# A change to a kernel

A Trainium2 kernel in Tile. Each change is traced through the code before it is run; then its result is given, and at the end why.

## The inputs

From the reference program:

~~~python
D_MODEL = 1024
BATCH = 1
SEQ = 256
DEPTH = 1
N_META = 16
NORM_EPS = 1e-6
HG_HEADS = 8
HG_DK = D_MODEL // HG_HEADS
HG_DV = D_MODEL // HG_HEADS
HG_WIDTH = HG_HEADS * HG_DK
HG_CHUNK = 16
MLA_HEADS = 8
QK_NOPE = 128
QK_ROPE = 64
V_HEAD = 128
Q_LORA = 256
KV_LORA = 256
ROPE_THETA = 10000.0
ATTN_BLOCK = 128
FFN_HIDDEN = ((8 * D_MODEL + 3 * 256 - 1) // (3 * 256)) * 256
IN_SIZES = (HG_WIDTH, HG_WIDTH, HG_WIDTH, HG_WIDTH,
            Q_LORA, KV_LORA, QK_ROPE,
            D_MODEL, D_MODEL)
IN_COLS = sum(IN_SIZES)
DEPTH_2 = 2
D_MIX = D_MODEL
D_CONV = D_MIX // 2
CONV_WIDTH = 31
N_HEADS = 8
HEAD_DIM = 64
D_ATTN = N_HEADS * HEAD_DIM
N_IDX_HEADS = 8
IDX_DIM = 64
TOPK_MAX = 256
Q_BLOCK = 64
POS_BLOCK = 128
LN_EPS = 1e-5
IDX_SCALE = IDX_DIM ** -0.5
IDX_W_SCALE = N_IDX_HEADS ** -0.5
DEEPNORM_ALPHA = (2.0 * DEPTH_2) ** 0.25
DEEPNORM_BETA = (8.0 * DEPTH_2) ** -0.25
D_IN = sum(IN_SIZES_2)
_drawn_inputs = setup_inputs
def setup_inputs(seed=0):
    out = dict(first_inputs(seed))
    for name, value in second_inputs(seed + 1).items():
        if name != "x":
            out[name + "_2"] = value
    return out
def setup_inputs(seed=0):
    import zlib
    import numpy as np
    out = dict(_drawn_inputs(seed))
    spreads = {}
    factors = {'b_gate': 6.228,
     'lb_logits': 2.87,
     'q_a_norm_g': 4.014,
     'kv_a_norm_g': 3.595,
     'ffn_post_g': 2.691,
     'conv_b_2': 8.0,
     'conv_ln_g_2': 8.0,
     'conv_ln_b_2': 8.0,
     'post_ln_g_2': 3.706,
     'post_ln_b_2': 4.009}
    for name, (base, spread) in spreads.items():
        noise = np.random.default_rng([zlib.crc32(name.encode()), seed]).standard_normal(out[name].shape)
        drawn = base * np.exp(spread * noise) if base else spread * noise
        out[name] = __import__('jax').numpy.asarray(drawn.astype(out[name].dtype))
    for name, factor in factors.items():
        out[name] = (out[name] * factor).astype(out[name].dtype)
    return out
~~~

## The kernel

This version passes the check below.

~~~python
import math
from contextlib import ExitStack
import numpy as np
import concourse.bass as bass
import concourse.tile as tile
from concourse import mybir
from concourse._compat import with_exitstack
F32 = mybir.dt.float32
F32R = mybir.dt.float32r
BF16 = mybir.dt.bfloat16
I32 = mybir.dt.int32
AF = mybir.ActivationFunctionType
ALU = mybir.AluOpType
AX = mybir.AxisListType
PSUM = bass.MemoryType.PSUM
P = 128
D = 1024
KD = D // P
NM = 16
S = 256
L = NM + S
NH = 8
FH = 2816
KF = FH // P
DIN2 = 4168
CW = 31
PADW = CW - 1
UW = PADW + L + 2
NDVE = 2
ORDER = [4,6,0,2]
TOPK = min(256, L // 4)
EPS = 1e-6
LN_EPS = 1e-5
ALPHA = 4.0 ** 0.25
NEG = -1e30
MARK = -3.4e38
BIGV = 3.0e38
W1 = NM + P
XC = ((NM, P), (NM + P, P))
C_ID = 0
C_B1 = C_ID + 128
C_B2 = C_B1 + W1
C_COS = C_B2 + L
C_SIN = C_COS + L
C_HM = C_SIN + L
C_BM = C_HM + 8
C_DL = C_BM + 16
C_END = C_DL + 32
LEVELS = (0, 1, 2, 4, 8, 16)
PR = {}
_r = 0
for _n, _c in (("mix_pre", 8), ("lb", 16), ("b_gate", 16), ("hg_norm", 1), ("qa", 2), ("kva", 2), ("ffn_pre", 8),
               ("conv_b", 8), ("ln_g", 8), ("ln_b", 8), ("post_g", 16), ("post_b", 16)):
    PR[_n] = _r
    _r += _c
NPR = _r
PARAMS = (("mix_pre", "mix_pre_g"), ("lb", "lb_logits"), ("b_gate", "b_gate"), ("hg_norm", "hg_norm_g"),
          ("qa", "q_a_norm_g"), ("kva", "kv_a_norm_g"), ("ffn_pre", "ffn_pre_g"), ("conv_b", "conv_b_2"),
          ("ln_g", "conv_ln_g_2"), ("ln_b", "conv_ln_b_2"), ("post_g", "post_ln_g_2"), ("post_b", "post_ln_b_2"))
C_CW = NPR
C_WV = C_CW + 2 * 4 * CW
C_PRM = C_WV + 2 * P
def weight_plan():
    def by_cols(name, layer, starts, width=P):
        return [(name, layer, ((c, c + width),), 0, KD) for c in starts]
    def by_rows(name, layer, kt):
        return [(name, layer, ((hf * 512, hf * 512 + 512),), k, 2) for hf in range(2) for k in range(0, kt, 2)]
    p = by_cols("w_in", 0, list(range(0, 4608, P)) + list(range(4672, 6720, P))) + by_cols("w_in", 0, [4608], 64)
    p += [("w_kv_b", 0, ((512 * i, 512 * i + 512),), 0, 2) for i in range(4)]
    for i in range(4):
        c = 384 * i
        p.append(("w_q_b", 0, ((c, c + P), (c + 192, c + 320), (c + P, c + 192), (c + 320, c + 384)), 0, 2))
    p += by_cols("w_hg_o", 0, range(0, D, P)) + by_cols("w_mla_o", 0, range(0, D, P)) + by_rows("w_out", 0, KD)
    p += by_cols("w_ffn_in", 0, range(0, 2 * FH, P)) + by_rows("w_ffn_out", 0, KF)
    for l in range(2):
        p += by_cols("w_in_2", l, range(0, 4096, P)) + by_cols("w_in_2", l, [4096], 72) + by_rows("w_out_2", l, KD)
    return p
def chunk_size(ch):
    return P * ch[4] * sum(b - a for a, b in ch[2])
def pack_weights(inputs):
    parts = []
    for name, layer, cols, k0, kn in weight_plan():
        w = inputs[name][layer][k0 * P:(k0 + kn) * P]
        w = np.concatenate([w[:, a:b] for a, b in cols], axis=1) if len(cols) > 1 else w[:, cols[0][0]:cols[0][1]]
        parts.append(w.reshape(kn, P, -1).transpose(1, 0, 2).reshape(-1))
    return np.concatenate(parts)
def pack_params(inputs):
    cols = [inputs[src].reshape(-1, P).T for _, src in PARAMS]
    cv = inputs["conv_w_2"]
    cols.append(cv.reshape(2, 4 * CW, P).transpose(2, 0, 1).reshape(P, -1))
    pad = np.concatenate([cv, np.zeros((2, 1, 512), cv.dtype)], axis=1)
    cols.append(pad.reshape(2, 8, 4, 4, 4, 32).transpose(2, 5, 0, 3, 4, 1).reshape(P, -1))
    return np.ascontiguousarray(np.concatenate(cols, axis=1))
def const_tables():
    c = np.zeros((P, C_END), np.float32)
    c[:, C_ID:C_ID + P] = np.eye(P, dtype=np.float32)
    q = np.arange(P)[:, None]
    c[:, C_B1:C_B1 + W1] = np.where(np.arange(W1)[None] <= q + NM, 0.0, NEG)
    c[:, C_B2:C_B2 + L] = np.where(np.arange(L)[None] <= q + W1, 0.0, NEG)
    inv = np.float32(1.0) / (np.float32(10000.0) ** (np.arange(0, 64, 2, dtype=np.float32) / np.float32(64)))
    ang = np.arange(L, dtype=np.float32)[None, :] * inv[:, None].astype(np.float32)
    co, si = np.cos(ang), np.sin(ang)
    for b in range(4):
        c[32 * b:32 * b + 32, C_COS:C_COS + L] = co
        c[32 * b:32 * b + 32, C_SIN:C_SIN + L] = si if b % 2 else -si
    c[:, C_HM:C_HM + 8] = (q // 16 == np.arange(8)[None]).astype(np.float32)
    c[:16, C_BM:C_BM + 16] = np.where(np.arange(16)[None] <= np.arange(16)[:, None], 0.0, NEG)
    c[:, C_DL:C_DL + 32] = (q % 32 == np.arange(32)[None]).astype(np.float32)
    m = np.zeros((P, len(LEVELS), P), np.int32)
    s, t = np.arange(P)[:, None], np.arange(P)[None]
    for i, h in enumerate(LEVELS):
        if h == 0:
            m[:, i] = s == t
        else:
            m[:, i] = (s // (2 * h) == t // (2 * h)) & (s % (2 * h) < h) & (t % (2 * h) >= h)
    return c, m
@with_exitstack
def tile_two_blocks(ctx, tc, a, out, dbg=None):
    nc = tc.nc
    V, A, G, T = nc.vector, nc.scalar, nc.gpsimd, nc.tensor
    cp = ctx.enter_context(tc.tile_pool(name="cp", bufs=1))
    sp = ctx.enter_context(tc.tile_pool(name="sp", bufs=1))
    wp = ctx.enter_context(tc.tile_pool(name="wp", bufs=3))
    tp = ctx.enter_context(tc.tile_pool(name="tp", bufs=2))
    sm = ctx.enter_context(tc.tile_pool(name="sm", bufs=2))
    dp = ctx.enter_context(tc.tile_pool(name="dp", bufs=2, space=bass.MemoryType.DRAM))
    pa = ctx.enter_context(tc.tile_pool(name="pa", bufs=4, space=PSUM))
    pm = ctx.enter_context(tc.tile_pool(name="pm", bufs=4, space=PSUM))
    def big(tag, shape, dt=F32, name=None):
        return sp.tile(shape, dt, tag=tag, name=name or tag)
    def tmp(shape, tag, dt=F32, bufs=None, name=None):
        return tp.tile(shape, dt, tag=tag, name=name or tag, bufs=bufs)
    def psa(name="acc"):
        return pa.tile([P, 512], F32, tag="acc", name=name)
    def psm(name="mis"):
        return pm.tile([P, 512], F32, tag="mis", name=name)
    def dump(name, ap):
        if dbg and name in dbg:
            nc.sync.dma_start(dbg[name], ap)
    xtok = big("s2", [P, 2, D], name="xtok")
    xv = a["x"][0].rearrange("(c p) d -> p c d", p=P)
    mtok = big("s5", [NM, 2, D], name="mtok")
    idt = cp.tile([P, P], F32, name="idt")
    for c in range(2):
        nc.sync.dma_start(xtok[:, c], xv[:, c])
    nc.sync.dma_start(mtok[:, 0], a["meta_tokens"])
    nc.sync.dma_start(idt, a["cst"][:, C_ID:C_ID + P])
    prm = cp.tile([P, C_PRM], F32, name="prm")
    nc.sync.dma_start(prm[:, :NPR], a["prm"][:, :NPR])
    def par(key, i=0, n=1):
        return prm[:, PR[key] + i:PR[key] + i + n]
    ident = idt
    ones = cp.tile([P, 1], F32, name="ones")
    V.memset(ones, 1.0)
    onesln = cp.tile([P, P], F32, name="onesln")
    V.memset(onesln, 1.0 / 512)
    wrm = cp.tile([P, 1], F32, name="wrm")
    A.activation(wrm, ones, AF.Tanh)
    mhalf = cp.tile([P, 8], F32, name="mhalf")
    G.memset(mhalf, -0.5)
    def rsqrt(x, n):
        y = sm.tile([P, 8], F32, tag="rsq", name="rsq", bufs=4)
        G.tensor_tensor(y[:, :n], x, mhalf[:, :n], op=ALU.pow)
        return y
    def spans(N):
        return [(o, min(P, N - o)) for o in range(0, N, P)]
    def col_sums(acc, N):
        ps = psm("cols")
        for c, (o, n) in enumerate(spans(N)):
            T.matmul(ps[:n, c:c + 1], lhsT=acc[:, o:o + n], rhs=ones[:, 0:1], start=True, stop=True)
        return ps
    def affine_cols(ps, N, mul, add):
        x = sm.tile([P, 4], F32, tag="rsx", name="rsx")
        nfull = N // P
        V.tensor_scalar(x[:, :nfull], ps[:, :nfull], mul, add, op0=ALU.mult, op1=ALU.add)
        nt = nfull
        if N % P:
            V.memset(x[:, nfull:nfull + 1], 1.0)
            V.tensor_scalar(x[:N % P, nfull:nfull + 1], ps[:N % P, nfull:nfull + 1], mul, add, op0=ALU.mult, op1=ALU.add)
            nt += 1
        return x[:, :nt], nt
    def bcast(r, N):
        pr = psm("rb")
        for c, (o, n) in enumerate(spans(N)):
            T.matmul(pr[:, o:o + n], lhsT=r[:n, c:c + 1].broadcast_to([n, P]), rhs=ident[:n, :n], start=True, stop=True)
        return pr
    def rstd_b(acc, N, dim, eps):
        x, nt = affine_cols(col_sums(acc, N), N, 1.0 / dim, eps)
        return bcast(rsqrt(x, nt), N)
    def sumsq_init(acc, src, N):
        A.activation(acc[:, :N], src, AF.Square)
    def sumsq_add(acc, src, N):
        sq = tmp([P, L], "sq")
        A.activation(sq[:, :N], src, AF.Square)
        V.tensor_tensor(acc[:, :N], acc[:, :N], sq[:, :N], op=ALU.add)
    def split(H, Lo, src, scale=None):
        if scale is None:
            A.activation(H, src, AF.Copy)
            V.tensor_tensor(Lo, src, H.bitcast(F32), op=ALU.subtract)
        else:
            A.activation(H, src, AF.Copy, scale=scale)
            V.scalar_tensor_tensor(Lo, src, scale, H.bitcast(F32), op0=ALU.mult, op1=ALU.subtract)
    offs, o = {}, 0
    for ch in weight_plan():
        offs[ch[0], ch[1], ch[2][0][0], ch[3]] = (o, ch)
        o += chunk_size(ch)
    def load_w(name, layer, c0, k0=0):
        o, ch = offs[name, layer, c0, k0]
        n, kt = chunk_size(ch) // P, ch[4]
        raw = wp.tile([P, 1024], F32, tag="wr", name="wr")
        H = wp.tile([P, 1024], F32R, tag="wh", name="wh")
        Lo = wp.tile([P, 1024], F32R, tag="wl", name="wl")
        nc.sync.dma_start(raw[:, :n], a["wpk"][o:o + P * n].rearrange("(p n) -> p n", p=P))
        A.activation(H[:, :n], raw[:, :n], AF.Copy)
        V.tensor_tensor(Lo[:, :n], raw[:, :n], H[:, :n].bitcast(F32), op=ALU.subtract)
        return (H[:, :n].rearrange("p (k m) -> p k m", k=kt), Lo[:, :n].rearrange("p (k m) -> p k m", k=kt))
    def mm3(ps, w, x, start, stop):
        (wH, wL), (xH, xL) = w, x
        T.matmul(ps, lhsT=wH, rhs=xH, start=start, stop=False)
        T.matmul(ps, lhsT=wH, rhs=xL, start=False, stop=False)
        T.matmul(ps, lhsT=wL, rhs=xH, start=False, stop=stop)
    def gemm_tile(w, c0, mc, xk, N):
        ps = psa()
        kt = len(xk)
        H, Lo = load_w(*w, c0)
        for k in range(kt):
            mm3(ps[:mc, :N], (H[:, k], Lo[:, k]), xk[k], k == 0, k == kt - 1)
        return ps[:mc, :N]
    def ktiles(H, Lo, kt, c0, c1):
        return [(H[:, k, c0:c1], Lo[:, k, c0:c1]) for k in range(kt)]
    def mean_sq(src, acc, dim):
        jk = big("s8", [P, D], name="jk")
        A.activation(jk[:src.shape[0], :src.shape[-1]], src, AF.Square, scale=dim ** -0.5, accum_out=acc)
    ms = sm.tile([P, 4], F32, name="ms1")
    V.memset(ms, 1.0)
    xn = big("s10", [P, 2, D], name="xn")
    mn = big("s11", [NM, D], name="mn")
    mean_sq(xtok[:, 0], ms[:, 0:1], D)
    jk1 = big("s9", [P, D], name="jk1")
    V.scalar_tensor_tensor(jk1, xtok[:, 1], 1.0 / D, xtok[:, 1], op0=ALU.mult, op1=ALU.mult, accum_out=ms[:, 1:2])
    mean_sq(mtok[:, 0], ms[:NM, 2:3], D)
    V.tensor_scalar(ms[:, :3], ms[:, :3], EPS, None, op0=ALU.add)
    rx = rsqrt(ms[:, :3], 3)
    V.tensor_scalar(xn[:, 0], xtok[:, 0], rx[:, 0:1], None, op0=ALU.mult)
    A.activation(xn[:, 1], xtok[:, 1], AF.Copy, scale=rx[:, 1:2])
    V.tensor_scalar(mn, mtok[:, 0], rx[:NM, 2:3], None, op0=ALU.mult)
    uH = big("s0", [P, KD, L], F32R, name="uH")
    uL = big("s1", [P, KD, L], F32R, name="uL")
    for k in range(KD):
        pt = psm()
        T.transpose(pt[:, :NM], mn[:, k * P:k * P + P], ident[:NM, :NM])
        for c, (o, n) in enumerate(XC):
            T.transpose(pt[:, o:o + n], xn[:, c, k * P:k * P + P], ident)
        split(uH[:, k], uL[:, k], pt[:, :L], par("mix_pre", k))
    cst = cp.tile([P, C_END - C_COS], F32, name="cst")
    cb32 = big("s12", [P, W1 + L], name="cb32")
    cosT = cst[:, C_COS - C_COS:C_COS - C_COS + L]
    sinT = cst[:, C_SIN - C_COS:C_SIN - C_COS + L]
    hm = cst[:, C_HM - C_COS:C_HM - C_COS + 8]
    biasm = cst[:16, C_BM - C_COS:C_BM - C_COS + 16]
    delta = cst[:, C_DL - C_COS:C_DL - C_COS + 32]
    cw = prm[:, C_CW:C_WV].rearrange("p (l t) -> p l t", l=2)
    wv = prm[:, C_WV:].rearrange("p (l j x) -> p l j x", l=2, j=4)
    lb = cp.tile([P, 6, 8], F32, name="lb")
    V.tensor_tensor(lb[:, 0], par("lb", 0, 8), par("lb", 8, 8), op=ALU.max)
    for i in range(2):
        V.tensor_tensor(lb[:, 1 + i], par("lb", 8 * i, 8), lb[:, 0], op=ALU.subtract)
        A.activation(lb[:, 1 + i], lb[:, 1 + i], AF.Exp)
    V.tensor_tensor(lb[:, 0], lb[:, 1], lb[:, 2], op=ALU.add)
    V.reciprocal(lb[:, 0], lb[:, 0])
    V.tensor_tensor(lb[:, 1], lb[:, 1], lb[:, 0], op=ALU.mult)
    c1, c0, c1h, nc1h = lb[:, 2], lb[:, 3], lb[:, 4], lb[:, 5]
    V.tensor_scalar(c1, lb[:, 1], -0.5, 0.5, op0=ALU.mult, op1=ALU.add)
    V.tensor_tensor(c0, lb[:, 1], c1, op=ALU.add)
    V.tensor_scalar(c1h, c1, 0.5, None, op0=ALU.mult)
    V.tensor_scalar(nc1h, c1, -0.5, None, op0=ALU.mult)
    hbg = cp.tile([P, 16], F32, name="hbg")
    V.tensor_scalar(hbg, par("b_gate", 0, 16), 0.5, None, op0=ALU.mult)
    gnh = cp.tile([P, 1], F32, name="gnh")
    V.tensor_scalar(gnh, par("hg_norm"), 0.5, None, op0=ALU.mult)
    win = ("w_in", 0)
    u_all = ktiles(uH, uL, KD, 0, L)
    u_x = ktiles(uH, uL, KD, NM, L)
    def tanh_of(ps, N, bias=0.0):
        t = tmp([P, L], "th", bufs=2)
        A.activation(t[:, :N], ps, AF.Tanh, scale=0.5, bias=bias)
        return t[:, :N]
    f = big("s3", [P, NH, L], name="f")
    Kd = big("s4", [P, NH, L], name="Kd")
    Qd = big("s5", [P, NH, S], name="Qd")
    for h in range(NH):
        ps = gemm_tile(win, 1024 + h * P, P, u_all, L)
        t = tanh_of(ps, L)
        V.tensor_scalar(f[:, h], t, c1[:, h:h + 1], c0[:, h:h + 1], op0=ALU.mult, op1=ALU.add)
        V.tensor_scalar(Kd[:, h], t, nc1h[:, h:h + 1], c1h[:, h:h + 1], op0=ALU.mult, op1=ALU.add)
    for h in range(NH):
        ps = gemm_tile(win, h * P, P, u_x, S)
        t = tanh_of(ps, S)
        V.scalar_tensor_tensor(Qd[:, h], t, 1.0, ps, op0=ALU.add, op1=ALU.mult)
    msk = big("s6", [P, len(LEVELS), P], I32, name="msk")
    nc.sync.dma_start(cst, a["cst"][:, C_COS:])
    nc.sync.dma_start(mtok[:, 1], a["meta_tokens_2"])
    nc.sync.dma_start(msk, a["msk"])
    nc.sync.dma_start(cb32, a["cst"][:, C_B1:C_COS])
    nc.sync.dma_start(prm[:, NPR:], a["prm"][:, NPR:])
    V.tensor_scalar(prm[:, C_CW:], prm[:, C_CW:], 0.5, None, op0=ALU.mult)
    identb = cp.tile([P, P], BF16, name="identb")
    V.tensor_copy(identb, ident)
    cbias = cp.tile([P, W1 + L], BF16, name="cbias")
    V.tensor_copy(cbias, cb32)
    bias1, bias2 = cbias[:, :W1], cbias[:, W1:]
    m2T = cp.tile([P, KD, NM], F32, name="m2T")
    pt = psm("m2")
    for k in range(KD):
        T.transpose(pt[:, k * NM:k * NM + NM], mtok[:, 1, k * P:k * P + P], ident[:NM, :NM])
    A.copy(m2T, pt[:, :KD * NM].rearrange("p (k t) -> p k t", k=KD))
    dump("f", f)
    dump("K0", Kd)
    dump("Q0", Qd)
    Am = big("s8", [P, 2, NH, P], name="Amat")
    G.memset(Am, 0.0)
    Kmz = big("kmz", [P, 1152], name="Kmz")
    G.memset(Kmz, 0.0)
    def level_mm(h, g):
        for c in range(2):
            ps = psm("lev")
            for j in range(4):
                hd = 4 * g + j
                T.matmul(ps[:, j * P:j * P + P], lhsT=Kd[:, hd, NM + c * P:NM + c * P + P],
                         rhs=Qd[:, hd, c * P:c * P + P], start=True, stop=True)
            dst = Am[:, c, 4 * g:4 * g + 4]
            pv = ps.rearrange("p (h t) -> p h t", h=4)
            if h < 32:
                i = LEVELS.index(h)
                V.copy_predicated(dst, msk[:, i].unsqueeze(1).broadcast_to([P, 4, P]), pv)
            else:
                for b in range(P // (2 * h)):
                    s0 = 2 * h * b
                    A.copy(dst[s0:s0 + h, :, s0 + h:s0 + 2 * h], pv[s0:s0 + h, :, s0 + h:s0 + 2 * h])
    def q_update(g, h, tot, off):
        gs = slice(4 * g, 4 * g + 4)
        nb = S // (2 * h)
        qv = Qd[:, gs].rearrange("p h (b two s) -> p h b two s", two=2, s=h)[:, :, :, 1]
        tv = tot[:, gs, off:off + 2 * nb].rearrange("p h (b two) -> p h b two", two=2)[:, :, :, 0]
        if h == 1:
            qv = qv[:, :, :, 0]
            V.tensor_tensor(qv, qv, tv, op=ALU.mult)
        else:
            V.tensor_tensor(qv, qv, tv.unsqueeze(3).broadcast_to([P, 4, nb, h]), op=ALU.mult)
    tots = {1: f}
    for g in range(2):
        level_mm(0, g)
    for g in range(2):
        gs = slice(4 * g, 4 * g + 4)
        V.tensor_tensor(Qd[:, gs], Qd[:, gs], f[:, gs, NM:], op=ALU.mult)
    h = 1
    while h <= 64:
        for g in range(2):
            level_mm(h, g)
        tot = tots[h]
        n = tot.shape[2]
        off = NM // h if h <= 16 else 0
        nt = big("hv0" if h == 1 else f"tot{2 * h}", [P, NH, n // 2 if h <= 8 else S // (2 * h)], name=f"tot{2 * h}")
        tots[2 * h] = nt
        for g in range(2):
            gs = slice(4 * g, 4 * g + 4)
            if h <= 8:
                nb = L // (2 * h)
                kv = Kd[:, gs].rearrange("p h (b two s) -> p h b two s", two=2, s=h)[:, :, :, 0]
                tv = tot[:, gs].rearrange("p h (b two) -> p h b two", two=2)
            else:
                nb = S // (2 * h)
                kv = Kd[:, gs, NM:].rearrange("p h (b two s) -> p h b two s", two=2, s=h)[:, :, :, 0]
                tv = tot[:, gs, off:off + 2 * nb].rearrange("p h (b two) -> p h b two", two=2)
            if h == 1:
                kv = kv[:, :, :, 0]
                V.tensor_tensor(kv, kv, tv[:, :, :, 1], op=ALU.mult)
            else:
                V.tensor_tensor(kv, kv, tv[:, :, :, 1].unsqueeze(3).broadcast_to([P, 4, nb, h]), op=ALU.mult)
            q_update(g, h, tot, off)
            V.tensor_tensor(nt[:, gs], tv[:, :, :, 0], tv[:, :, :, 1], op=ALU.mult)
        h *= 2
    A12 = big("s9", [P, NH, P], name="A12")
    for g in range(2):
        ps = psm("a12")
        for j in range(4):
            hd = 4 * g + j
            T.matmul(ps[:, j * P:j * P + P], lhsT=Kd[:, hd, NM:NM + P], rhs=Qd[:, hd, P:S], start=True, stop=True)
        A.copy(A12[:, 4 * g:4 * g + 4], ps.rearrange("p (h t) -> p h t", h=4))
    for g in range(2):
        q_update(g, P, tots[P], 0)
    V.tensor_copy(Kmz.rearrange("p (h c) -> p h c", c=144)[:, :, 0:NM], Kd[:, :, 0:NM])
    ps = psm("amet")
    for hd in range(NH):
        T.matmul(ps[:, :S], lhsT=Kmz[:, hd * P:hd * P + P], rhs=Qd[:, hd], start=hd == 0, stop=hd == NH - 1)
    Amet = big("amet", [P, S], name="Amet")
    A.copy(Amet, ps[:, :S])
    dump("A", Am)
    dump("A12", A12)
    dump("Amet", Amet)
    def to_tokens(srcT, Vt, g):
        for c, (o, n) in enumerate(XC):
            pt = psm("vtr")
            for j in range(4):
                T.transpose(pt[:, j * P:j * P + P], srcT[:, j, o:o + n], ident)
            A.copy(Vt[:, c, 4 * g:4 * g + 4], pt.rearrange("p (h t) -> p h t", h=4))
    def meta_part(vm, src, g):
        V.tensor_copy(vm[:, 4 * g:4 * g + 4], src[:, :, 0:NM])
    def meta_values(vm, name):
        pt = psm("vmt")
        T.transpose(pt[:, :P], vm, ident)
        Vz = big("vmz", [P, NH, P], name=name)
        V.tensor_tensor(Vz, pt[:, :P].unsqueeze(1).broadcast_to([P, NH, P]),
                        hm.unsqueeze(2).broadcast_to([P, NH, P]), op=ALU.mult)
        return Vz
    Vh = big("s7", [P, 2, NH, P], name="Vh")
    vm = tmp([P, NH, NM], "sq", name="vm")
    hiT = [big(f"rp{g}", [P, 4, L], name=f"hiT{g}") for g in range(2)]
    for h in range(NH):
        ps = gemm_tile(win, 2048 + h * P, P, u_all, L)
        A.copy(hiT[h // 4][:, h % 4], ps)
        if h % 4 == 3:
            to_tokens(hiT[h // 4], Vh, h // 4)
            meta_part(vm, hiT[h // 4], h // 4)
    Vmz = meta_values(vm, "Vmz")
    on = big("s3", [P, 2, NH, P], name="on")
    for c in range(2):
        mso = sm.tile([P, 8], F32, tag="mso", name="mso")
        pss = []
        for g in range(2):
            ps = psm("ohg")
            pss.append(ps)
            for j in range(4):
                hd = 4 * g + j
                o = ps[:, j * P:j * P + P]
                T.matmul(o, lhsT=Am[:, c, hd], rhs=Vh[:, c, hd], start=True, stop=False)
                if c:
                    T.matmul(o, lhsT=A12[:, hd], rhs=Vh[:, 0, hd], start=False, stop=False)
                T.matmul(o, lhsT=Amet[:, c * P:c * P + P], rhs=Vmz[:, hd], start=False, stop=True)
            for j in range(4):
                jk = tmp([P, P], "sq", name="jk")
                A.activation(jk, ps[:, j * P:j * P + P], AF.Square, accum_out=mso[:, 4 * g + j:4 * g + j + 1])
        V.tensor_scalar(mso, mso, 1.0 / P, EPS, op0=ALU.mult, op1=ALU.add)
        ro = rsqrt(mso, 8)
        for g in range(2):
            V.tensor_tensor(on[:, c, 4 * g:4 * g + 4], pss[g].rearrange("p (h t) -> p h t", h=4),
                            ro[:, 4 * g:4 * g + 4].unsqueeze(2).broadcast_to([P, 4, P]), op=ALU.mult)
    dump("on", on)
    def swap_halves(dst, src):
        for b in range(4):
            s = b ^ 1
            nc.scalar.dma_start(dst[32 * b:32 * b + 32], src[32 * s:32 * s + 32])
    lat = big("s15", [P, 8, L], F32R, name="lat")
    def norm_small(c0, g_key, xk, N, i0):
        raw = tmp([P, 2, L], "x2", name="raw")
        acc = tmp([P, L], "nacc")
        for j in range(2):
            ps = gemm_tile(win, c0 + j * P, P, xk, N)
            (sumsq_init if j == 0 else sumsq_add)(acc, ps, N)
            A.copy(raw[:, j, :N], ps)
        rb = rstd_b(acc, N, 256, EPS)
        H, Lo = lat[:, i0:i0 + 2, :N], lat[:, i0 + 2:i0 + 4, :N]
        for j in range(2):
            V.scalar_tensor_tensor(raw[:, j, :N], raw[:, j, :N], par(g_key, j), rb[:, :N], op0=ALU.mult, op1=ALU.mult)
            split(H[:, j], Lo[:, j], raw[:, j, :N])
        return ktiles(H, Lo, 2, 0, N)
    ckvn = norm_small(4352, "kva", u_all, L, 0)
    cqn = norm_small(4096, "qa", u_x, S, 4)
    kp = tmp([P, 2, L], "x2", name="kp")
    ps = gemm_tile(win, 4608, 64, u_all, L)
    A.copy(kp[:64, 0], ps)
    A.copy(kp[64:, 0], ps)
    swap_halves(kp[:, 1], kp[:, 0])
    kr = big("kr", [P, L], name="kr")
    V.tensor_tensor(kr, kp[:, 0], cosT, op=ALU.mult)
    V.tensor_tensor(kp[:, 1], kp[:, 1], sinT, op=ALU.mult)
    V.tensor_tensor(kr, kr, kp[:, 1], op=ALU.add)
    kn = big("s12", [P, NH, L], name="kn")
    Vl = big("s13", [P, 2, NH, P], name="Vl")
    vm = big("tot4", [P, NH, NM], name="vml")
    for h2 in range(4):
        if h2 % 2 == 0:
            vT = big("hv0", [P, 4, L], name="vT")
        H, Lo = load_w("w_kv_b", 0, h2 * 512)
        for j in range(2):
            for kind in range(2):
                ps = psa()
                o = j * 256 + kind * P
                for k in range(2):
                    mm3(ps[:, :L], (H[:, k, o:o + P], Lo[:, k, o:o + P]), ckvn[k], k == 0, k == 1)
                A.copy(vT[:, 2 * (h2 % 2) + j] if kind else kn[:, 2 * h2 + j], ps[:, :L])
        if h2 % 2:
            to_tokens(vT, Vl, h2 // 2)
            meta_part(vm, vT, h2 // 2)
    Vlm = meta_values(vm, "Vlm")
    mscale = 192.0 ** -0.5
    qn = big("s10", [P, NH, S], name="qn")
    qz = big("s11", [P, NH, S], name="qz")
    qzv = qz.rearrange("p (a two) t -> p a two t", two=2)
    G.memset(qzv[64:, :, 0], 0.0)
    G.memset(qzv[:64, :, 1], 0.0)
    qr = big("rp0", [P, 4, L], name="qr")
    qs = big("rp1", [P, 4, L], name="qs")
    for p2 in range(4):
        H, Lo = load_w("w_q_b", 0, p2 * 384)
        for j in range(2):
            ps = psa()
            for k in range(2):
                mm3(ps[:, :S], (H[:, k, j * P:j * P + P], Lo[:, k, j * P:j * P + P]), cqn[k], k == 0, k == 1)
            A.mul(qn[:, 2 * p2 + j], ps[:, :S], mscale)
        ps = psa()
        for k in range(2):
            mm3(ps[:, :S], (H[:, k, S:384], Lo[:, k, S:384]), cqn[k], k == 0, k == 1)
        A.mul(qr[:, p2, :S], ps[:, :S], mscale)
    swap_halves(qs[:, :, :S], qr[:, :, :S])
    def rope(dst_lo, dst_hi, r, s, W, o):
        cb = cosT[:, o:o + W].unsqueeze(1).broadcast_to([P, 4, W])
        sb = sinT[:, o:o + W].unsqueeze(1).broadcast_to([P, 4, W])
        V.tensor_tensor(r, r, cb, op=ALU.mult)
        G.tensor_tensor(s, s, sb, op=ALU.mult)
        if dst_hi is None:
            V.tensor_tensor(dst_lo, r, s, op=ALU.add)
        else:
            V.tensor_tensor(r, r, s, op=ALU.add)
            A.copy(dst_lo, r[:64])
            A.copy(dst_hi, r[64:])
    rope(qzv[:64, :, 0], qzv[64:, :, 1], qr[:, :, :S], qs[:, :, :S], S, NM)
    def softmax(sc, hd, W, ps, bias):
        T.matmul(ps, lhsT=identb, rhs=bias, start=False, stop=True)
        row = sc[:, hd, :W]
        mx = sm.tile([P, 2], F32, tag="mx", name="mx", bufs=4)
        V.tensor_reduce(mx[:, 0:1], ps, axis=AX.X, op=ALU.max, negate=True)
        A.activation(row, ps, AF.Exp, bias=mx[:, 0:1], accum_out=mx[:, 1:2])
        V.reciprocal(mx[:, 1:2], mx[:, 1:2])
        A.activation(row, row, AF.Copy, scale=mx[:, 1:2])
    P1 = big("s6", [P, NH, W1], name="P1")
    P2 = big("s4", [P, NH, L], name="P2")
    for qt, (pt_, W, bias) in enumerate(((P1, W1, bias1), (P2, L, bias2))):
        for hd in range(NH):
            ps = psm("sc")
            T.matmul(ps[:, :W], lhsT=qn[:, hd, qt * P:qt * P + P], rhs=kn[:, hd, :W], start=True, stop=False)
            T.matmul(ps[:, :W], lhsT=qz[:, hd, qt * P:qt * P + P], rhs=kr[:, :W], start=False, stop=False)
            softmax(pt_, hd, W, ps[:, :W], bias)
    def transpose_p(P1, P2, PTm, mo, PT1, PT2):
        pt = psm("ptm")
        for i, src in enumerate((P1, P2)):
            pmt = tmp([P, NH, NM], "sq", name="pmt")
            A.copy(pmt, src[:, :, 0:NM])
            T.transpose(pt[:, i * P:i * P + P], pmt, ident)
        A.copy(PTm[:, mo:mo + S], pt[:, :S])
        for g in range(2):
            for src, o, dst in ((P1, NM, PT1[:, :, 0:P]), (P2, NM, PT1[:, :, P:S]), (P2, W1, PT2)):
                pt = psm("ptr")
                for j in range(4):
                    T.transpose(pt[:, j * P:j * P + P], src[:, 4 * g + j, o:o + P], ident)
                A.copy(dst[:, 4 * g:4 * g + 4], pt.rearrange("p (h t) -> p h t", h=4))
    PT1 = big("s5", [P, NH, S], name="PT1")
    PT2 = big("s9", [P, NH, P], name="PT2")
    PTm = big("amet", [P, S], name="PTm")
    transpose_p(P1, P2, PTm, 0, PT1, PT2)
    mlH = big("s7", [P, NH, S], F32R, name="mlH")
    mlL = big("s12", [P, NH, S], F32R, name="mlL")
    for hd in range(NH):
        ps = psm("pv")
        T.matmul(ps[:, :S], lhsT=Vl[:, 0, hd], rhs=PT1[:, hd], start=True, stop=False)
        T.matmul(ps[:, P:S], lhsT=Vl[:, 1, hd], rhs=PT2[:, hd], start=False, stop=False)
        T.matmul(ps[:, :S], lhsT=Vlm[:, hd], rhs=PTm, start=False, stop=True)
        split(mlH[:, hd], mlL[:, hd], ps[:, :S])
        if hd == 0:
            dump("pv0", mlH[:, 0].bitcast(F32))
    sg = big("s6", [P, NH, S], name="sg")
    for h in range(NH):
        ps = gemm_tile(win, 3072 + h * P, P, u_x, S)
        t = tanh_of(ps, S)
        V.scalar_tensor_tensor(sg[:, h], t, 1.0, ps, op0=ALU.add, op1=ALU.mult)
    hgH = big("s8", [P, NH, S], F32R, name="hgH")
    hgL = big("s10", [P, NH, S], F32R, name="hgL")
    for hd in range(NH):
        pt = psm("otr")
        for c in range(2):
            T.transpose(pt[:, c * P:c * P + P], on[:, c, hd], ident)
        V.tensor_tensor(sg[:, hd], sg[:, hd], pt[:, :S], op=ALU.mult)
        split(hgH[:, hd], hgL[:, hd], sg[:, hd], gnh)
    mix = big("s15", [P, KD, S], name="mix")
    gates = {}
    for j in range(KD):
        ps = gemm_tile(win, 4672 + j * P, P, u_x, S)
        A.activation(mix[:, j], ps, AF.Tanh, scale=0.5, bias=hbg[:, j:j + 1])
    tb = big("s11", [P, KD, S], name="tb")
    for j in range(KD):
        ps = gemm_tile(win, 5696 + j * P, P, u_x, S)
        A.activation(tb[:, j], ps, AF.Tanh, scale=0.5, bias=hbg[:, 8 + j:9 + j])
    hg_k = ktiles(hgH, hgL, KD, 0, S)
    ml_k = ktiles(mlH, mlL, KD, 0, S)
    for j in range(KD):
        ps = gemm_tile(("w_hg_o", 0), j * P, P, hg_k, S)
        V.scalar_tensor_tensor(mix[:, j], mix[:, j], 1.0, ps, op0=ALU.add, op1=ALU.mult)
    mxH = big("s0", [P, KD, S], F32R, name="mxH")
    mxL = big("s1", [P, KD, S], F32R, name="mxL")
    for j in range(KD):
        ps = gemm_tile(("w_mla_o", 0), j * P, P, ml_k, S)
        V.scalar_tensor_tensor(tb[:, j], tb[:, j], 1.0, ps, op0=ALU.add, op1=ALU.mult)
        V.tensor_tensor(mix[:, j], mix[:, j], tb[:, j], op=ALU.add)
        split(mxH[:, j], mxL[:, j], mix[:, j], 0.5)
    dump("mix", mix)
    def gemm_tok(w, xk, hf, meta=None, order=None):
        pss = [psa() for _ in range(2)]
        pme = psm("meta") if meta is not None else None
        kt = len(xk)
        order = order or list(range(0, kt, 2))
        for k0 in order:
            H, Lo = load_w(*w, hf * 512, k0)
            for j in range(2):
                k = k0 + j
                st, en = k == order[0], k == order[-1] + 1
                for c in range(2):
                    xh, xl = (t[:, c * P:c * P + P] for t in xk[k])
                    T.matmul(pss[c], lhsT=xh, rhs=H[:, j], start=st, stop=False)
                    T.matmul(pss[c], lhsT=xh, rhs=Lo[:, j], start=False, stop=False)
                    T.matmul(pss[c], lhsT=xl, rhs=H[:, j], start=False, stop=en)
                if meta is not None:
                    T.matmul(pme[:48], lhsT=meta[:, k], rhs=H[:, j], start=st, stop=False)
                    T.matmul(pme[:48], lhsT=meta[:, k], rhs=Lo[:, j], start=False, stop=en)
        return pss if meta is None else (pss, pme)
    def row_bcast(rows):
        t = big("s13", [P, 2, D], name="gb")
        for i, row in enumerate(rows):
            nc.sync.dma_start(t[:, i], row.broadcast_to([P, D]))
        return t[:, 0], t[:, 1]
    def rms_residual(w, xk, gb, rpre=None):
        yg = big("s10", [P, 2, D], name="yg")
        mq = sm.tile([P, 2, 2], F32, tag="mq", name="mq")
        for hf in range(2):
            pss = gemm_tok(w, xk, hf)
            for c in range(2):
                mean_sq(pss[c], mq[:, c, hf:hf + 1], D)
            for c in range(2):
                V.tensor_tensor(yg[:, c, hf * 512:hf * 512 + 512], pss[c], gb[:, hf * 512:hf * 512 + 512], op=ALU.mult)
        m = sm.tile([P, 2], F32, tag="mq2", name="mq2")
        if rpre is None:
            for c in range(2):
                V.tensor_scalar(m[:, c:c + 1], mq[:, c, 0:1], mq[:, c, 1:2], EPS, op0=ALU.add, op1=ALU.add)
            r = rsqrt(m, 2)
        else:
            rr = sm.tile([P, 2], F32, tag="rr", name="rr")
            V.tensor_tensor(rr, rpre, rpre, op=ALU.mult)
            for c in range(2):
                V.tensor_scalar(m[:, c:c + 1], mq[:, c, 0:1], mq[:, c, 1:2], rr[:, c:c + 1], op0=ALU.add, op1=ALU.mult)
            V.tensor_scalar(m, m, EPS, None, op0=ALU.add)
            r = rsqrt(m, 2)
            V.tensor_tensor(r[:, :2], r[:, :2], rpre, op=ALU.mult)
        for hf in range(2):
            for c in range(2):
                sl = slice(hf * 512, hf * 512 + 512)
                V.scalar_tensor_tensor(xtok[:, c, sl], yg[:, c, sl], r[:, c:c + 1], xtok[:, c, sl], op0=ALU.mult, op1=ALU.add)
    def feature_major(src, k):
        pt = psm("ftr")
        for c in range(2):
            T.transpose(pt[:, c * P:c * P + P], src[:, c, k * P:k * P + P], ident)
        return pt[:, :S]
    gb, gb_ffn = row_bcast((a["mix_post_g"], a["ffn_post_g"]))
    rms_residual(("w_out", 0), ktiles(mxH, mxL, KD, 0, S), gb)
    fiH = big("s0", [P, KD, S], F32R, name="fiH")
    fiL = big("s1", [P, KD, S], F32R, name="fiL")
    for j in range(KD):
        split(fiH[:, j], fiL[:, j], feature_major(xtok, j), par("ffn_pre", j))
    ms = sm.tile([P, 2], F32, name="ms2")
    for c in range(2):
        mean_sq(xtok[:, c], ms[:, c:c + 1], D)
    V.tensor_scalar(ms, ms, EPS, None, op0=ALU.add)
    r2c = cp.tile([P, 2], F32, name="r2c")
    G.tensor_tensor(r2c, ms, mhalf[:, :2], op=ALU.pow)
    rbp = bcast(r2c, S)
    r2b = big("amet", [P, S], name="r2b")
    A.copy(r2b, rbp[:, :S])
    dump("h1", xtok)
    fi_k = ktiles(fiH, fiL, KD, 0, S)
    aT = ["s3", "s4", "s5"], ["s6", "s7", "s8"]
    aH = [big(aT[0][i], [P, min(8, KF - 8 * i), S], F32R, name=f"aH{i}") for i in range(3)]
    aL = [big(aT[1][i], [P, min(8, KF - 8 * i), S], F32R, name=f"aL{i}") for i in range(3)]
    wfi = ("w_ffn_in", 0)
    for j in range(KF):
        ps = gemm_tile(wfi, j * P, P, fi_k, S)
        gt = tmp([P, L], "rl", name="gt")[:, :S]
        V.tensor_tensor(gt, ps, r2b, op=ALU.mult)
        t = tanh_of(gt, S)
        V.scalar_tensor_tensor(gt, t, 1.0, gt, op0=ALU.add, op1=ALU.mult)
        ps = gemm_tile(wfi, FH + j * P, P, fi_k, S)
        V.tensor_tensor(gt, gt, ps, op=ALU.mult)
        split(aH[j // 8][:, j % 8], aL[j // 8][:, j % 8], gt, 0.5)
    rms_residual(("w_ffn_out", 0), [(aH[j // 8][:, j % 8], aL[j // 8][:, j % 8]) for j in range(KF)], gb_ffn, r2c)
    dump("h2", xtok)
    hH = big("s0", [P, KD, L], F32R, name="hH0")
    hL = big("s1", [P, KD, L], F32R, name="hL0")
    split(hH[:, :, :NM], hL[:, :, :NM], m2T)
    for j in range(KD):
        split(hH[:, j, NM:], hL[:, j, NM:], feature_major(xtok, j))
    for l in range(2):
        last = l == 1
        q0 = NM if last else 0
        NQ = L - q0
        w = ("w_in_2", l)
        k_all = ktiles(hH, hL, KD, 0, L)
        k_x = ktiles(hH, hL, KD, NM, L)
        k_q = k_x if last else k_all
        c3 = big("s3", [P, NH * P + 1200], name="c3")
        c6 = big("s6", [P, NH * W1 + 1024], name="c6")
        def proj4(c0, kt, N, dst, scale=1.0):
            for j in range(4):
                ps = gemm_tile(w, c0 + j * P, P, kt, N)
                A.mul(dst[:, j, :N], ps, scale)
        def zero_pad(z):
            zv = z.rearrange("p (a two) t -> p a two t", two=2)
            G.memset(zv[64:, :, 0], 0.0)
            G.memset(zv[:64, :, 1], 0.0)
            return zv[:64, :, 0], zv[64:, :, 1]
        def silu2(c0, kt, N, dst):
            for j in range(4):
                ps = gemm_tile(w, c0 + j * P, P, kt, N)
                t = tanh_of(ps, N)
                V.scalar_tensor_tensor(dst[:, j, :N], t, 1.0, ps, op0=ALU.add, op1=ALU.mult)
        u4 = c3[:, NH * P:].rearrange("p (g t) -> p g t", g=4)
        w4 = c6[:, NH * W1:].rearrange("p (g b m) -> p g b m", g=4, b=8)
        UT = NQ + 28
        def conv_pe(j):
            G.tensor_tensor(w4.rearrange("p g b m -> p (g b) m"), wv[:, l, j].unsqueeze(2).broadcast_to([P, 32, 32]),
                            delta.unsqueeze(1).broadcast_to([P, 32, 32]), op=ALU.mult)
            for tau in range(4):
                nc.gpsimd.dma_start(u4[32 * tau:32 * tau + 32, :, :UT],
                                    ud[j - NDVE, :, q0 + tau:q0 + tau + UT].rearrange("(g c) t -> c g t", g=4))
            ps = psa("cvp")
            for b in range(8):
                for g in range(4):
                    T.matmul(ps[32 * g:32 * g + 32, :NQ], lhsT=w4[:, g, b], rhs=u4[:, g, 4 * b:4 * b + NQ],
                             start=b == 0, stop=b == 7)
            A.activation(c[:, j, :NQ], ps[:, :NQ], AF.Identity, bias=par("conv_b", 4 * l + j))
        yH = big("s12", [P, KD, L], F32R, name=f"yH{l}")
        yL = big("s15", [P, KD, L], F32R, name=f"yL{l}")
        gz = big("s11", [P, 2, 4, L], name="gz")
        sza, sz = gz[:, 0], gz[:, 1]
        u2 = big("s7", [P, 4, UW], name="u2")
        G.memset(u2[:, :, :PADW], 0.0)
        G.memset(u2[:, :, PADW + L:], 0.0)
        ud = dp.tile([4 - NDVE, P, UW], F32, name="ud")
        tg = big("kmz", [P, 4, L], name="tg")
        for j in range(4):
            ps = gemm_tile(w, 512 + j * P, P, k_all, L)
            A.activation(tg[:, j], ps, AF.Tanh, scale=0.5)
        for j in range(4):
            ps = gemm_tile(w, j * P, P, k_all, L)
            V.scalar_tensor_tensor(u2[:, j, PADW:PADW + L], tg[:, j], 1.0, ps, op0=ALU.add, op1=ALU.mult)
            if j >= NDVE:
                nc.gpsimd.dma_start(ud[j - NDVE], u2[:, j])
        c = big("kmz", [P, 4, L], name="cv")
        kw = tmp([P, L], "nacc", name="kw")
        ps = gemm_tile(w, 4096, 72, k_all, L)
        A.copy(kw[:72], ps)
        wiq = sm.tile([P, 2, 8], F32, tag="wiq", name="wiq")
        pt = psm("wit")
        for t, (o, n) in enumerate(XC):
            T.transpose(pt[:, t * 72:t * 72 + 72], kw[:72, o:o + n], ident[:72, :72])
        A.mul(wiq, pt[:, :144].rearrange("p (t c) -> p t c", t=2)[:, :, 64:72], 8.0 ** -0.5)
        kis = tmp([P, 2, L], "x2", name="kis")
        A.copy(kis[:64, 0], kw[:64])
        A.copy(kis[64:, 0], kw[:64])
        swap_halves(kis[:, 1], kis[:, 0])
        kir = big("kr", [P, L], name=f"kir{l}")
        V.tensor_tensor(kir, kis[:, 0], cosT, op=ALU.mult)
        V.tensor_tensor(kis[:, 1], kis[:, 1], sinT, op=ALU.mult)
        V.tensor_tensor(kir, kir, kis[:, 1], op=ALU.add)
        qiz = big("s5", [P, NH, S], name="qiz")
        zlo, zhi = zero_pad(qiz)
        qr = big("rp0", [P, 4, L], name="qir")
        qs = big("rp1", [P, 4, L], name="qis")
        proj4(3584, k_x, S, qr)
        swap_halves(qs[:, :, :S], qr[:, :, :S])
        rope(zlo, zhi, qr[:, :, :S], qs[:, :, :S], S, NM)
        vT = big("hv0", [P, 4, L], name="vT2")
        proj4(2560, k_all, L, vT)
        Vt = big("s13", [P, 2, 4, P], name="Vt2")
        to_tokens(vT, Vt, 0)
        Vm = big("vmz", [P, 4, P], name="Vm2")
        pt = psm("vmt")
        vm4 = tmp([P, P], "sq", name="vm4")
        V.tensor_copy(vm4.rearrange("p (a two s) -> p a two s", a=4, two=2)[:, :, 0], vT[:, :, 0:NM])
        V.tensor_copy(vm4.rearrange("p (a two s) -> p a two s", a=4, two=2)[:, :, 1], vT[:, :, 0:NM])
        T.transpose(pt[:, :P], vm4, ident)
        for a4 in range(4):
            V.tensor_tensor(Vm[:, a4].rearrange("p (two v) -> p two v", two=2), pt[:, :P].rearrange("p (two v) -> p two v", two=2),
                            hm[:, 2 * a4:2 * a4 + 2].unsqueeze(2).broadcast_to([P, 2, 64]), op=ALU.mult)
        qz = big("s4", [P, NH, L], name="qz2")
        zlo, zhi = zero_pad(qz[:, :, :NQ])
        qr = big("rp0", [P, 4, L], name="q2r")
        qs = big("rp1", [P, 4, L], name="q2s")
        proj4(1536, k_q, NQ, qr, 0.125)
        swap_halves(qs[:, :, :NQ], qr[:, :, :NQ])
        rope(zlo, zhi, qr[:, :, :NQ], qs[:, :, :NQ], NQ, q0)
        conv_pe(2)
        silu2(1024, k_q, NQ, sz)
        sel = tmp([P, 2, L], "x2", name="sel")
        selb = big("selb", [P, 2, L], BF16, name="selb")
        for t, (W, bias) in enumerate(((W1, bias1), (L, bias2))):
            sc = sel[:, t]
            for hd in range(NH):
                ps = psm("isc")
                T.matmul(ps[:, :W], lhsT=qiz[:, hd, t * P:t * P + P], rhs=kir[:, :W], start=True, stop=True)
                rl = tmp([P, L], "rl")
                A.activation(rl[:, :W], ps[:, :W], AF.Relu, scale=0.125)
                V.scalar_tensor_tensor(sc[:, :W], rl[:, :W], wiq[:, t, hd:hd + 1], bias if hd == 0 else sc[:, :W],
                                       op0=ALU.mult, op1=ALU.add)
            if t == 1:
                dump(f"isc{l}", sc)
            left = TOPK
            while left > 0:
                m8 = sm.tile([P, 8], F32, tag="m8", name="m8")
                V.max(m8, sc[:, :W])
                if left < 8:
                    V.memset(m8[:, left:], BIGV)
                V.match_replace(out=sc[:, :W], in_to_replace=m8, in_values=sc[:, :W], imm_value=MARK)
                left -= 8
            V.tensor_scalar(sc[:, :W], sc[:, :W], 2.0 * NEG, NEG, op0=ALU.is_gt, op1=ALU.mult)
            V.tensor_tensor(selb[:, t, :W], sc[:, :W], bias, op=ALU.add)
        kk = big("s9", [P, 4, L], name="kk")
        qr = big("rp0", [P, 4, L], name="k2r")
        qs = big("rp1", [P, 4, L], name="k2s")
        proj4(2048, k_all, L, qr)
        swap_halves(qs, qr)
        rope(kk, None, qr, qs, L, 0)
        conv_pe(3)
        PTm = big("amet", [P, L], name="PTm2")
        if not last:
            ps = psm("scm")
            for hd in range(NH):
                T.matmul(ps[:NM, hd * NM:hd * NM + NM], lhsT=qz[:, hd, 0:NM], rhs=kk[:, hd // 2, 0:NM], start=True, stop=True)
            Pm = tmp([NM, NH, NM], "sq", name="pm")
            V.tensor_tensor(Pm, ps[:NM, :P].rearrange("p (h s) -> p h s", h=NH),
                            biasm.unsqueeze(1).broadcast_to([NM, NH, NM]), op=ALU.add)
            mm_ = sm.tile([NM, 2, NH], F32, tag="mm_", name="mm_")
            V.tensor_reduce(mm_[:, 0], Pm, axis=AX.X, op=ALU.max)
            V.tensor_tensor(Pm, Pm, mm_[:, 0].unsqueeze(2).broadcast_to([NM, NH, NM]), op=ALU.subtract)
            A.activation(Pm, Pm, AF.Exp)
            V.tensor_reduce(mm_[:, 1], Pm, axis=AX.X, op=ALU.add)
            V.reciprocal(mm_[:, 1], mm_[:, 1])
            V.tensor_tensor(Pm, Pm, mm_[:, 1].unsqueeze(2).broadcast_to([NM, NH, NM]), op=ALU.mult)
            pt = psm("pmt")
            T.transpose(pt[:, :NM], Pm, ident[:NM, :NM])
            A.copy(PTm[:, :NM], pt[:, :NM])
        silu2(3072, k_q, NQ, sza)
        P1 = c6[:, :NH * W1].rearrange("p (h k) -> p h k", h=NH)
        P2 = big("s8", [P, NH, L], name="P22")
        for t, (pp, W) in enumerate(((P1, W1), (P2, L))):
            for hd in range(NH):
                ps = psm("sc")
                qo = (NM - q0) + t * P
                T.matmul(ps[:, :W], lhsT=qz[:, hd, qo:qo + P], rhs=kk[:, hd // 2, :W], start=True, stop=False)
                softmax(pp, hd, W, ps[:, :W], selb[:, t, :W])
        PT1 = big("s5", [P, NH, S], name="PT12")
        PT2 = c3[:, :NH * P].rearrange("p (h k) -> p h k", h=NH)
        transpose_p(P1, P2, PTm, NM, PT1, PT2)
        for a4 in range(4):
            ps = psm("pv")
            T.matmul(ps[:, q0:L], lhsT=Vm[:, a4], rhs=PTm[:, q0:L], start=True, stop=False)
            for j in range(2):
                hd = 2 * a4 + j
                T.matmul(ps[64 * j:64 * j + 64, W1:L], lhsT=Vt[:, 1, a4, 64 * j:64 * j + 64], rhs=PT2[:, hd], start=False, stop=False)
                T.matmul(ps[64 * j:64 * j + 64, NM:L], lhsT=Vt[:, 0, a4, 64 * j:64 * j + 64], rhs=PT1[:, hd], start=False, stop=True)
            V.tensor_tensor(sza[:, a4, :NQ], sza[:, a4, :NQ], ps[:, q0:L], op=ALU.mult)
            split(yH[:, 4 + a4, :NQ], yL[:, 4 + a4, :NQ], sza[:, a4, :NQ], 0.5)
        for j in range(NDVE):
            V.tensor_scalar(c[:, j, :NQ], u2[:, j, q0:q0 + NQ], cw[:, l, j:j + 1], par("conv_b", 4 * l + j), op0=ALU.mult, op1=ALU.add)
            for tap in range(1, CW):
                V.scalar_tensor_tensor(c[:, j, :NQ], u2[:, j, q0 + tap:q0 + tap + NQ], cw[:, l, 4 * tap + j:4 * tap + j + 1],
                                       c[:, j, :NQ], op0=ALU.mult, op1=ALU.add)
        dump(f"cv{l}", c)
        acc = tmp([P, L], "nacc")
        V.tensor_tensor(acc[:, :NQ], c[:, 0, :NQ], c[:, 1, :NQ], op=ALU.add)
        for j in (2, 3):
            V.tensor_tensor(acc[:, :NQ], acc[:, :NQ], c[:, j, :NQ], op=ALU.add)
        pmu = psm("mu")
        T.matmul(pmu[:, :NQ], lhsT=onesln, rhs=acc[:, :NQ], start=True, stop=True)
        acc = tmp([P, L], "nacc")
        for j in range(4):
            V.tensor_tensor(c[:, j, :NQ], c[:, j, :NQ], pmu[:, :NQ], op=ALU.subtract)
            (sumsq_init if j == 0 else sumsq_add)(acc, c[:, j, :NQ], NQ)
        rb = rstd_b(acc, NQ, 512, LN_EPS)
        for j in range(4):
            V.scalar_tensor_tensor(c[:, j, :NQ], c[:, j, :NQ], par("ln_g", 4 * l + j), rb[:, :NQ], op0=ALU.mult, op1=ALU.mult)
            A.activation(c[:, j, :NQ], c[:, j, :NQ], AF.Identity, bias=par("ln_b", 4 * l + j))
            t = tanh_of(c[:, j, :NQ], NQ)
            V.scalar_tensor_tensor(c[:, j, :NQ], t, 1.0, c[:, j, :NQ], op0=ALU.add, op1=ALU.mult)
            V.tensor_tensor(c[:, j, :NQ], c[:, j, :NQ], sz[:, j, :NQ], op=ALU.mult)
            split(yH[:, j, :NQ], yL[:, j, :NQ], c[:, j, :NQ], 0.25)
        dump(f"y{l}", yH.bitcast(F32))
        gb, bb = row_bcast((a["post_ln_g_2"][l:l + 1], a["post_ln_b_2"][l:l + 1]))
        xo = NM - q0
        y_k = ktiles(yH, yL, KD, xo, NQ)
        w2 = ("w_out_2", l)
        n = big("s10", [P, 2, D], name="n")
        bst = sm.tile([P, 3, 2, 6], F32, tag="bst", name="bst")
        mv = sm.tile([P, 3, 4], F32, tag="mv", name="mv")
        meta = None
        if not last:
            meta = big("s6", [P, KD, 48], F32R, name="ym")
            nm = big("s11", [NM, D], name="nm")
            mtok2 = big("s4", [NM, D], name="mtok2")
            nc.sync.dma_start(mtok2, a["meta_tokens_2"])
            A.copy(meta[:, :, 0:NM], yH[:, :, 0:NM].bitcast(F32))
            A.copy(meta[:, :, NM:32], yH[:, :, 0:NM].bitcast(F32))
            A.copy(meta[:, :, 32:48], yL[:, :, 0:NM].bitcast(F32))
        for hf in range(2):
            sl = slice(hf * 512, hf * 512 + 512)
            res = gemm_tok(w2, y_k, hf, meta, ORDER)
            pss = res if last else res[0]
            for c in range(2):
                V.scalar_tensor_tensor(n[:, c, sl], xtok[:, c, sl], ALPHA, pss[c], op0=ALU.mult, op1=ALU.add)
                V.bn_stats(bst[:, c, hf], n[:, c, sl])
            if not last:
                A.copy(nm[:, sl], res[1][32:48])
                V.tensor_tensor(nm[:, sl], nm[:, sl], res[1][:NM], op=ALU.add)
                V.scalar_tensor_tensor(nm[:, sl], mtok2[:, sl], ALPHA, nm[:, sl], op0=ALU.mult, op1=ALU.add)
                V.bn_stats(bst[:NM, 2, hf], nm[:, sl])
        for c in range(2 if last else 3):
            rows = NM if c == 2 else P
            V.bn_aggr(mv[:rows, c, 0:2], bst[:rows, c])
            V.tensor_scalar(mv[:rows, c, 2:3], mv[:rows, c, 1:2], LN_EPS, None, op0=ALU.add)
            G.tensor_tensor(mv[:rows, c, 3:4], mv[:rows, c, 2:3], mhalf[:rows, 0:1], op=ALU.pow)
        if not last:
            V.tensor_scalar(nm, nm, mv[:NM, 2, 0:1], mv[:NM, 2, 3:4], op0=ALU.subtract, op1=ALU.mult)
            for hf in range(2):
                for c in range(2):
                    sl = slice(hf * 512, hf * 512 + 512)
                    V.tensor_scalar(n[:, c, sl], n[:, c, sl], mv[:, c, 0:1], mv[:, c, 3:4], op0=ALU.subtract, op1=ALU.mult)
            hH = big("s0", [P, KD, L], F32R, name="hH1")
            hL = big("s1", [P, KD, L], F32R, name="hL1")
            for j in range(KD):
                pt = psm("ftr")
                T.transpose(pt[:, :NM], nm[:, j * P:j * P + P], ident[:NM, :NM])
                for c, (o, m) in enumerate(XC):
                    T.transpose(pt[:, o:o + m], n[:, c, j * P:j * P + P], ident)
                hf32 = tmp([P, L], "rl", name="hf32")
                V.tensor_scalar(hf32, pt[:, :L], par("post_g", 8 * l + j), par("post_b", 8 * l + j), op0=ALU.mult, op1=ALU.add)
                split(hH[:, j], hL[:, j], hf32)
            for c in range(2):
                G.tensor_tensor(xtok[:, c], n[:, c], gb, op=ALU.mult)
                G.tensor_tensor(xtok[:, c], xtok[:, c], bb, op=ALU.add)
            dump("h3", xtok)
        else:
            for hf in range(2):
                for c in range(2):
                    sl = slice(hf * 512, hf * 512 + 512)
                    V.scalar_tensor_tensor(n[:, c, sl], n[:, c, sl], mv[:, c, 0:1], gb[:, sl], op0=ALU.subtract, op1=ALU.mult)
                    V.scalar_tensor_tensor(n[:, c, sl], n[:, c, sl], mv[:, c, 3:4], bb[:, sl], op0=ALU.mult, op1=ALU.add)
                    nc.sync.dma_start(out[0, c * P:c * P + P, sl], n[:, c, sl])
_RAW = ['x', 'meta_tokens', 'meta_tokens_2', 'mix_post_g', 'ffn_post_g', 'post_ln_g_2', 'post_ln_b_2']
def given_arrays(inputs):
    inputs = {k: np.asarray(v) for k, v in inputs.items()}
    given = {name: np.ascontiguousarray(inputs[name]) for name in _RAW}
    given["wpk"] = pack_weights(inputs)
    given["prm"] = pack_params(inputs)
    given["cst"], given["msk"] = const_tables()
    return given
def kernel(**inputs):
    import concourse.bacc as _bacc
    from concourse.bass_utils import run_bass_kernel_spmd as _run
    nc = _bacc.Bacc("TRN2", target_bir_lowering=False, num_devices=1)
    arrays, args = {}, {}
    for name, arr in given_arrays(inputs).items():
        arrays[f"in_{name}_dram"] = arr
        args[name] = nc.dram_tensor(f"in_{name}_dram", arr.shape, mybir.dt.from_np(arr.dtype), kind="ExternalInput").ap()
    out = nc.dram_tensor("out_0_dram", (1, S, D), F32, kind="ExternalOutput").ap()
    with tile.TileContext(nc, schedule_with_timeline_sim=True) as tc:
        tile_two_blocks(tc, args, out)
    r = _run(nc, [arrays], core_ids=[0])
    return r.results[0]["out_0_dram"]
~~~

## The check

Each version is built for the chip and then run in the instruction-level simulator with its race detector on. The run must end, and the outputs must be finite and agree with the reference within bounds. A version can fail by a data race, a semaphore race, a deadlock, NaN or inf, wrong values, a read of memory that it has not written, or a refusal by the build. The simulator fills memory that was never written with NaN and refuses most reads of bytes that still belong to an earlier tile. Tile gives a tile its slot at its first write; tiles of one tag take their slots in the order in which the code first writes them, while other ready work may be reordered; a deadlock over slots is found when the kernel is built.

## Change 1, to the kernel above

~~~diff
--- before.py
+++ after.py
@@ -27,7 +27,7 @@
 PADW = CW - 1
 UW = PADW + L + 2
 NDVE = 2
-ORDER = [4,6,0,2]
+ORDER = [0,2,4,6]
 TOPK = min(256, L // 4)
 EPS = 1e-6
 LN_EPS = 1e-5
@@ -845,7 +845,6 @@
             pt = psm("pmt")
             T.transpose(pt[:, :NM], Pm, ident[:NM, :NM])
             A.copy(PTm[:, :NM], pt[:, :NM])
-        silu2(3072, k_q, NQ, sza)
         P1 = c6[:, :NH * W1].rearrange("p (h k) -> p h k", h=NH)
         P2 = big("s8", [P, NH, L], name="P22")
         for t, (pp, W) in enumerate(((P1, W1), (P2, L))):
@@ -866,6 +865,7 @@
                 T.matmul(ps[64 * j:64 * j + 64, NM:L], lhsT=Vt[:, 0, a4, 64 * j:64 * j + 64], rhs=PT1[:, hd], start=False, stop=True)
             V.tensor_tensor(sza[:, a4, :NQ], sza[:, a4, :NQ], ps[:, q0:L], op=ALU.mult)
             split(yH[:, 4 + a4, :NQ], yL[:, 4 + a4, :NQ], sza[:, a4, :NQ], 0.5)
+        silu2(3072, k_q, NQ, sza)
         for j in range(NDVE):
             V.tensor_scalar(c[:, j, :NQ], u2[:, j, q0:q0 + NQ], cw[:, l, j:j + 1], par("conv_b", 4 * l + j), op0=ALU.mult, op1=ALU.add)
             for tap in range(1, CW):
~~~

### Trace

1. Hunks in order.
 - `ORDER` changes from `[4,6,0,2]` to `[0,2,4,6]`. It is the k-pair order of `gemm_tok(w2, y_k, hf, meta, ORDER)`, touching tags `wr`/`wh`/`wl`, `acc` and `mis`.
 - `silu2(3072, k_q, NQ, sza)` is removed before the `P1`/`P2` score loop. It wrote `sza = gz[:, 0]`, tag `s11`, through `psa` banks and tag `th`.
 - The same call is added after the `a4` loop and before the `NDVE` convolution loop.

2. Does the new order break the accumulation flags? In `gemm_tok`, `st, en = k == order[0], k == order[-1] + 1`. First trip: k0=0, k=0, st true, and the first matmul into each `pss[c]` has start. Middle trip: k0=4, k=4 and 5, both false. Last trip: k0=6, k=7, and `order[-1] + 1` = 7, so en is true. Inside j, only the first of the three matmuls takes `start=st` and only the third takes `stop=en`. The `pme` pair follows the same pattern. All eight k are visited once. Closed.

3. Are the weight chunks available for this order? `by_rows("w_out_2", l, KD)` registers k0 = 0, 2, 4, 6 for each half, and `offs[name, layer, c0, k0]` finds each. `load_w` makes one raw, one H and one Lo per call, as before, and their consumers follow directly. Only the sequence of k differs, so the sum changes in rounding order alone. Closed for values.

4. Does the new order wait on something that needs a later instruction? k=0..3 read `yH`/`yL` halves written by the convolution tail, and k=4..7 those written by the `a4` loop. Both are emitted before `gemm_tok`. No cycle arises there.

5. Who writes `sza` now, and when? In code order for l=0:
 - `gz = big("s11", [P, 2, 4, L], name="gz")` creates the tile, and `sza, sz = gz[:, 0], gz[:, 1]`.
 - `silu2(1024, k_q, NQ, sz)` writes `gz[:, 1]`, which is 4·272 = 1088 floats per partition at float offset 1088. This first write gives `gz` its slot.
 - `silu2(3072, k_q, NQ, sza)` used to write `gz[:, 0]`, floats 0..1087. It now comes later.
 - In the `a4` loop: `V.tensor_tensor(sza[:, a4, :NQ], sza[:, a4, :NQ], ps[:, q0:L], op=ALU.mult)`.

6. Does any other line fill `gz[:, 0]` before that multiply? The uses of `sza` are the unpacking, the `silu2` call, the multiply and the `split`. The uses of `gz` are only the two slices. Trip a4=0 with l=0, NQ=272, reads floats 0..271 of `gz`; a4=3 reads floats 816..1087. None of these has been written under this tile. The multiply itself is the first writer of each piece, but it reads the same piece as input.

7. Could the scheduler place the moved call ahead of the multiply? The moved `V.scalar_tensor_tensor(dst[:, j, :NQ], t, 1.0, ps, ...)` writes bytes that the earlier-coded multiply and `split` read, so the tracked dependency keeps it after them. The order is fixed on every schedule.

8. What do the bytes hold? Tag `s11` has one slot (`sp`, bufs=1), and the preceding tile there is `tb`, `[P, KD, S]`, 2048 floats per partition. Floats 0..1087 were filled by `tb`, so they are finite leftovers rather than never-written NaN. The read therefore meets bytes that still belong to an earlier tile, which the check says the simulator refuses.

9. What would follow if the read were let through? `split(yH[:, 4 + a4, :NQ], ...)` would pass leftover gate data times attention into `yH`, and the later `silu2` result would have no reader, since `split` has already run. The values would then be wrong, but that lies behind the refused read.

10. Does the moved call bring any fault of its own? Its neighbours on the vector engine are the last `split` and the convolution's `tensor_scalar` into `c`; it writes `sza` with fp32 in SBUF and one PSUM input, which is legal. `hH`/`hL` are still live at that point, since `hH1` is created after. The `psa` tile is consumed within each trip. Closed.

11. Weighing: the order change holds in flags and coverage. The certain fault on every schedule is the `a4=0` multiply in layer 0 reading `gz[:, 0]` before any write under that tile, over bytes left by `tb`. Wrong values rank behind it, met only if the read were allowed. The forecast is a stale-tile read.

Verdict before the run: it reads memory that it has not written, or goes out of bounds (chance of passing: 2 in 100).

### Result

The version read memory that it had not written, or went out of bounds.

~~~text
RuntimeError: Attempt to read data for sbuf tensor gz_5823 (id: 685) accessed memory that's potentially conflicting with
  - tb_2778 (line 130, id: 307)
~~~

## Trying a fix

Step 8 of the trace found this fault: `gz_5823` (id 685) is the tile being read, and `tb_2778` (id 307, with line 130 belonging to it) is the earlier `s11` tile. The gate must precede the `a4` loop; right after `transpose_p` keeps it behind the scores.

~~~diff
--- before.py
+++ after.py
@@ -857,4 +857,5 @@
         PT2 = c3[:, :NH * P].rearrange("p (h k) -> p h k", h=NH)
         transpose_p(P1, P2, PTm, NM, PT1, PT2)
+        silu2(3072, k_q, NQ, sza)
         for a4 in range(4):
             ps = psm("pv")
@@ -866,5 +867,4 @@
             V.tensor_tensor(sza[:, a4, :NQ], sza[:, a4, :NQ], ps[:, q0:L], op=ALU.mult)
             split(yH[:, 4 + a4, :NQ], yL[:, 4 + a4, :NQ], sza[:, a4, :NQ], 0.5)
-        silu2(3072, k_q, NQ, sza)
         for j in range(NDVE):
             V.tensor_scalar(c[:, j, :NQ], u2[:, j, q0:q0 + NQ], cw[:, l, j:j + 1], par("conv_b", 4 * l + j), op0=ALU.mult, op1=ALU.add)
~~~

All four `silu2` trips now write `gz[:, 0]` over `NQ` columns before the multiply reads them, so the stale read closes in both layers. No tile or byte is added. `acc`, `th` and the weight tags are written in a new order only against the `mis` work, and each `acc` tile is drained within its trip. `[0,2,4,6]` stays and changes only rounding, which is the small risk against the bounds. Chance of passing: 94 in 100.

The patched version passed the check.

The run confirms that the early call supplies `sza` in both layers and that `[0,2,4,6]` stays in bounds; it was not run on a chip. The patch cures the fault but gives up the delay past the `a4` loop. "must precede the `a4` loop" is too strong: only the multiply and `split` need the projection, so the call could stay late if both moved behind it.

## Why change 1 failed

The rule, that a tile's bytes must be written under that tile before most reads of them, comes from the check's text and the message. Before the change, `silu2(3072, k_q, NQ, sza)` stood ahead of the score loop and wrote `gz[:, 0]` in time. A chip would be harmed too: by the code, `split` sends old values times attention into `yH` and `yL`, and the late result has no reader in its own layer. That is not run.

The trace in hindsight. The forecast was right. Steps 5 to 8 decided it: the list of writers of `gz[:, 0]`, then the last owner of tag `s11`. Step 9 is false in "leftover gate data": by then `tb[:, j]` has been overwritten by `(tb + 1)` times the `w_mla_o` product, so the leftovers are the gated MLA branch. Its "would have no reader" holds only within a layer: layer 1's `gz` takes the same slot, and `nm`, between them, covers only 16 partitions, so layer 1 would read layer 0's late result on the others. Neither point touches the verdict. The result settles that the stale read is refused. The pass of the patched version, which keeps `ORDER = [0,2,4,6]`, agrees with steps 2 to 4. The wrong values of step 9 are the same fault carried on, and the patched version lacks them.

To carry over. When a producing call is moved past a reader of the same tile, check that earlier lines still write, under that tile, every byte read, since a write to another slice of the tile does not supply it.
